# A change to a kernel

A Trainium2 kernel in Tile. Each change is traced through the code before it is run; then its result is given, and at the end why.

## The inputs

From the reference program:

~~~python
D_MODEL = 1024
BATCH = 1
SEQ = 1024
DEPTH = 1
MLA_HEADS = 8
MLA_Q_LORA = 256
MLA_KV_LORA = 128
MLA_NOPE_DIM = 64
MLA_ROPE_DIM = 32
MLA_V_DIM = 64
ROPE_THETA = 10000.0
Q_BLOCK = 128
SC_DIM = 256
SC_WIDTH = 3
SSD_HEADS = 4
SSD_HEAD_DIM = 64
SSD_GROUPS = 2
SSD_STATE = 128
SSD_CONV_WIDTH = 4
SSD_CHUNK = 128
FFN_DIM = 2816
FFN_CONV_WIDTH = 3
NORM_EPS = 1e-6
MLA_QK_DIM = MLA_NOPE_DIM + MLA_ROPE_DIM
MLA_OUT = MLA_HEADS * MLA_V_DIM
SSD_DIM = SSD_HEADS * SSD_HEAD_DIM
SSD_CONV_DIM = SSD_DIM + 2 * SSD_GROUPS * SSD_STATE
SSD_IN = SSD_DIM + SSD_CONV_DIM + SSD_HEADS
IN_WIDTHS = (MLA_Q_LORA, MLA_KV_LORA, MLA_ROPE_DIM, SC_DIM, SC_DIM, SC_DIM, SSD_IN)
IN_SPLITS = tuple(int(v) for v in np.cumsum(IN_WIDTHS)[:-1])
D_IN = sum(IN_WIDTHS)
D_MIX = MLA_OUT + SC_DIM + SSD_DIM
N_HEADS_A = 4
HEAD_DIM_A = 64
W_A = N_HEADS_A * 2 * HEAD_DIM_A
N_HEADS_B = 4
HEAD_DIM_B = D_MODEL // 8
W_B = N_HEADS_B * HEAD_DIM_B
CONV_W = 4
MLSTM_CHUNK = 64
EPS = 1e-6
def setup_inputs(seed=0):
    out = dict(first_inputs(seed))
    for name, value in second_inputs(seed + 1).items():
        if name != "x":
            out[name + "_2"] = value
    return out
def setup_inputs(seed=0):
    import zlib
    import numpy as np
    out = dict(_drawn_inputs(seed))
    spreads = {}
    factors = {'norm_ffn_pre': 2.82,
     'norm_ffn_post': 11.037,
     'mla_q_norm': 8.0,
     'mla_kv_norm': 8.0,
     'ssd_conv_b': 7.781,
     'ssd_dt_bias': 22.368,
     'ssd_norm': 30.112,
     'norm_a_2': 111.666,
     'norm_b_2': 96.828,
     'ssd_a_log': 8.0,
     'ffn_conv_b': 4.972,
     'norm_post_2': 13.955}
    for name, (base, spread) in spreads.items():
        noise = np.random.default_rng([zlib.crc32(name.encode()), seed]).standard_normal(out[name].shape)
        drawn = base * np.exp(spread * noise) if base else spread * noise
        out[name] = __import__('jax').numpy.asarray(drawn.astype(out[name].dtype))
    for name, factor in factors.items():
        out[name] = (out[name] * factor).astype(out[name].dtype)
    return out
~~~

## The kernel

This version passes the check below. Parts that the changes do not touch are left out, as marked.

~~~python
import itertools
import math
from contextlib import ExitStack
import numpy as np
import concourse.bass as bass
import concourse.tile as tile
from concourse import mybir
from concourse.masks import make_identity
from concourse._compat import with_exitstack
F32 = mybir.dt.float32
F32R = mybir.dt.float32r
BF16 = mybir.dt.bfloat16
I32 = mybir.dt.int32
# ... lines 14 to 16 left out
PSUM = bass.MemoryType.PSUM
P = 128
S = 1024
D = 1024
NT = 8
EPS = 1e-6
NEG = -1e30
# ... lines 24 to 30 stand in the diff
    cp = ctx.enter_context(tc.tile_pool(name="const", bufs=1))
    sm = ctx.enter_context(tc.tile_pool(name="small", bufs=6))
    wp = ctx.enter_context(tc.tile_pool(name="wts", bufs=6))
    ap = ctx.enter_context(tc.tile_pool(name="arena", bufs=33))
    dp = ctx.enter_context(tc.tile_pool(name="dram", bufs=1, space=bass.MemoryType.DRAM))
    uid = [0]
    def nm(s):
        uid[0] += 1
        return f"{s}_{uid[0]}"
    def act_tile(shape, s="t", dt=F32):
        return ap.tile(shape, dt, tag="a", name=nm(s))
    def ex_tile(shape, s="ex"):
        return ap.tile(shape, F32, tag="ex", name=nm(s), bufs=4)
    def pt_tile(shape, s="pT", dt=F32):
        return ap.tile(shape, dt, tag="pT", name=nm(s), bufs=5)
    def ss_tile(shape, s="ss"):
        return ap.tile(shape, F32, tag="ssw", name=nm(s), bufs=2)
    def small(n, s="s"):
        return sm.tile([P, n], F32, tag=f"s{n}", name=nm(s))
    def mm(o, l, r, start, stop):
        nc.tensor.matmul(o, l, r, start=start, stop=stop)
# ... lines 52 to 58 left out
    identb = cp.tile([P, P], BF16, name="identb")
# ... lines 60 to 62 left out
    def tri(name, dt, fill_base, step_x, step_y, op, fill):
        t = cp.tile([P, P], dt, name=name)
        nc.gpsimd.memset(t, fill_base)
        nc.gpsimd.affine_select(out=t, in_=t, pattern=[[step_y, P]], compare_op=op, fill=fill, base=0,
                                channel_multiplier=step_x)
        return t
    cmask = tri("cmask", BF16, 0.0, 1, -1, ALU.is_ge, NEG)
# ... lines 70 to 86 left out
        return wp.tile(shape, dt, tag="hl", name=nm(s))
    def raw_tile(shape):
        return wp.tile(shape, F32, tag="raw", name=nm("raw"), bufs=2)
# ... lines 90 to 92 left out
    def wunit(srcs, kt, n, arena=False):
        mk = act_tile if arena else hl_tile
        raw = raw_tile([P, kt, n])
# ... lines 96 to 103 left out
    class HT:
        def __init__(self):
            self.t = {}
        def put(self, hf, j):
            if (hf, j) not in self.t:
                self.t[hf, j] = (act_tile([P, 2, 512], "hh", F32R), act_tile([P, 2, 512], "hl", F32R))
# ... lines 110 to 114 left out
    def norm_stages(get, gain, H, mk=None, on_pool=0):
        st = {}
        def n1(t):
            xt = get(t)
            xn = (mk or ex_tile)([P, D], "xn")
            ss = small(1)
            nc.scalar.activation(out=xn, in_=xt, func=AF.Square, accum_out=ss)
# ... lines 122 to 128 stand in the diff
                nc.vector.scalar_tensor_tensor(out=xn, in0=xt, scalar=r, in1=gain, op0=ALU.mult, op1=ALU.mult)
        def n3(t):
            hf, o = t // 4, (t % 4) * P
            xn = st.pop(t)[1]
            if callable(H):
                return H(t, xn)
            for q in range(2):
# ... lines 136 to 138 left out
                for j in range(2):
                    hi, lo = H.put(hf, 2 * q + j)
                    nc.scalar.copy(hi[:, :, o:o + P], pt[:, 2 * j:2 * j + 2, :])
                    nc.vector.tensor_tensor(out=lo[:, :, o:o + P], in0=pt[:, 2 * j:2 * j + 2, :],
                                            in1=hi[:, :, o:o + P].bitcast(F32), op=ALU.subtract)
        return n1, n2, n3
    def p_tr(shape=None):
        return ps.tile(shape or [P, 512], F32, tag="tp", name=nm("tp"), bufs=2)
    hooks = []
    def halfway():
        if hooks:
            hooks.pop()()
    def fm_mm(pt, w, H, kt):
        hi, lo = w
        for hf in range(2):
# ... lines 154 to 160 left out
    def tm_mm(o, units, H, t, some=range(8)):
        hf, c = t // 4, (t % 4) * P
        ks = []
# ... lines 164 to 172 left out
    class Pairs:
# ... lines 174 to 186 left out
                r = act_tile([P, 8, P], "raw")
# ... lines 188 to 219 left out
        def pieces(self, pt):
# ... lines 221 to 238 left out
            add = lambda o, x: nc.vector.tensor_tensor(out=o, in0=pt, in1=x, op=ALU.add)
# ... lines 240 to 250 left out
            else:
                add(f(1, 0), f(1, 0))
                add(f(7, 1), f(7, 1))
                t_ = u.pop((p, 1))
# ... lines 255 to 260 left out
        def result(self, p, which):
            return self.u.pop((p, (3, 7)[which]))
        def run(self, ps, done, also={}):
            due = []
            while self.done < len(self.seq):
                p, n = self.step(ps.tile([P, 512], F32, tag="m", name=nm("m")))
                if due:
                    due.pop(0)()
# ... lines 269 to 274 left out
    def tm_weights(w, cols, kc, arena=False):
        units = []
        n = sum(c1 - c0 for c0, c1 in cols)
        k = 0
        while k < 8:
            kk = min(kc, 8 - k)
            units.append(wunit([w[k * P:(k + kk) * P, c0:c1] for c0, c1 in cols], kk, n, arena))
            k += kk
        return units
# ... lines 284 to 298 stand in the diff
        nc.vector.tensor_scalar(out=nb, in0=mx[:, 0:1], scalar1=mx[:, 1:2] if n > 512 else -scale, scalar2=-scale if n > 512 else None,
                                op0=ALU.max if n > 512 else ALU.mult, **({"op1": ALU.mult} if n > 512 else {}))
        st[key] = (pts, nb)
    def soft_exp(st, key, ex, scale):
        pts, nb = st[key]
        sums = small(2, "sum")
        for i, (pt, b, w) in enumerate(pts):
            nc.scalar.activation(out=ex[:, b:b + w], in_=pt[:, 0:w], func=AF.Exp, scale=scale, bias=nb, accum_out=sums[:, i:i + 1])
        st[key] = (ex, sums, len(pts))
    def soft_rs(st, key):
        ex, sums, m = st[key]
# ... lines 310 to 314 left out
    c1 = ExitStack()
    cp1 = c1.enter_context(tc.tile_pool(name="const1", bufs=1))
    feat = cp.tile([P, 14 * 8 + 4 * 44], F32, name="feat")
    with tc.tile_pool(name="psA", bufs=3, space=PSUM) as ps:
# ... lines 319 to 368 left out
        ang, rn, tt, c_tm, s_tm, ns_tm = [trig[:, i] for i in range(6)]
# ... lines 370 to 384 left out
        def a_nm(t):
# ... lines 386 to 389 left out
            ct, st, nst = c_tm[:, t, :], s_tm[:, t, :], ns_tm[:, t, :]
# ... lines 391 to 398 left out
        def a_tr(t):
# ... lines 400 to 410 left out
            c0 = t * P
# ... lines 412 to 414 left out
        def rotary():
# ... lines 416 to 426 left out
            nc.vector.tensor_scalar(out=rn, in0=rn, scalar1=12582912.0, scalar2=None, op0=ALU.subtract)
# ... lines 428 to 437 left out
            nc.scalar.activation(out=tt, in_=ang, func=AF.Abs)
            nc.vector.tensor_scalar(out=tt, in0=tt, scalar1=-1.0, scalar2=math.pi / 2, op0=ALU.mult, op1=ALU.add)
            nc.scalar.activation(out=c_tm, in_=tt, func=AF.Sin)
        def rotary_q():
            cst = ss_tile([P, 8, P], "cst")
            nc.vector.memset(cst[:, :, 0:64], 0.0)
            nc.vector.tensor_copy(cst[:, :, 64:80], c_tm)
# ... lines 445 to 450 stand in the diff
            nc.vector.tensor_copy(CS[64:128, :], pt[64:128, :])
        def params():
            rows = tmp_tile([8, 8, P], "rows")
            rows2 = tmp_tile([8, 6, P], "rows2")
            rows3 = tmp_tile([44, 4, P], "rows3")
            nc.gpsimd.memset(rows, 0.0)
            nc.gpsimd.memset(rows2, 0.0)
            dq = nc.sync
            dq.dma_start(out=rows[:8, 0:4, :], in_=A["conv_qk_2"][0].rearrange("w (m p) -> m w p", p=P))
            dq.dma_start(out=rows[:6, 4:8, :], in_=A["ssd_conv_w"][0].rearrange("w (m p) -> m w p", p=P))
            dq.dma_start(out=rows2[:6, 0:1, :], in_=A["ssd_conv_b"].rearrange("w (m p) -> m w p", p=P))
            dq.dma_start(out=rows2[:2, 1:4, :], in_=A["sc_conv_w"][0].rearrange("w (m p) -> m w p", p=P))
            dq.dma_start(out=rows2[:4, 4:5, :], in_=A["norm_a_2"].rearrange("w (m p) -> m w p", p=P))
            dq.dma_start(out=rows2[:4, 5:6, :], in_=A["norm_b_2"].rearrange("w (m p) -> m w p", p=P))
            dq.dma_start(out=rows3[:44, 0:3, :], in_=A["ffn_conv_w"][0].rearrange("w (m p) -> m w p", p=P))
            dq.dma_start(out=rows3[:44, 3:4, :], in_=A["ffn_conv_b"].rearrange("w (m p) -> m w p", p=P))
            pt = ps.tile([P, 1024], F32, tag="p2", name="featp")
            spec = [(rows, i) for i in range(8)] + [(rows2, i) for i in range(6)]
            for i, (r, j) in enumerate(spec):
                nc.tensor.transpose(out=pt[:, i * 8:i * 8 + 8], in_=r[:, j, :], identity=ident[:8, :8])
            nc.vector.tensor_copy(feat[:, 0:112], pt[:, 0:112])
            pt = p_tr()
            for j in range(4):
# ... lines 474 to 481 stand in the diff
        zs = [act_tile([P, 4, 256], "zs") for _ in range(2)]
        def z_mm(t):
            pt = ps.tile([P, 1024], F32, tag="p2", name=nm("pz"))
            tm_mm(pt[:, :256], uz, H1, t)
            nc.scalar.activation(out=zs[t // 4][:, t % 4, :], in_=pt[:, :256], func=AF.Silu)
        def skip0(f):
            return lambda t: f(t) if t else None
        def ahead(t):
            if t + 4 < NT:
# ... lines 491 to 509 stand in the diff
            mix[j] = [act_tile([P, 2, 512], "mix") for _ in range(2)]
        mix_alloc(2)
        mix_alloc(3)
        ahead_w = {}
        def prefetch(c0):
            ahead_w[c0] = wunit([w_in[:, c0:c0 + P]], 8, P)
        def fm_unit(w, c0, H):
            u = ahead_w.pop(c0)
# ... lines 518 to 520 left out
        def conv_taps(acc, src, wf, width, m):
            for d in range(1, width):
                nc.vector.scalar_tensor_tensor(out=acc[:, d:S], in0=src[:, 0:S - d], scalar=wf(width - 1 - d, m),
                                               in1=acc[:, d:S], op0=ALU.mult, op1=ALU.add)
        xbc = [None] * 6
        ss_tag = ["tp", 2]
        def p_ss():
            return ps.tile([P, 512], F32, tag=ss_tag[0], name=nm("ss"), bufs=ss_tag[1])
# ... lines 529 to 603 left out
        def s_d(i):
# ... lines 605 to 617 left out
            for e in range(2):
# ... lines 619 to 622 left out
                st = pc[:, 3 * P + e * 64:3 * P + (e + 1) * 64]
# ... lines 624 to 701 left out
        V, qk, ktl = [], {}, []
        def project_v(j):
            V.append(act_tile([P, 2, 512], "V"))
            for i, o in enumerate(p_halves()):
                t = 2 * j + i
                th, tl = ckT[0][:, t * P:(t + 1) * P], ckT[1][:, t * P:(t + 1) * P]
                mm(o, th, kvh[:, 1, :], True, False)
                mm(o, th, kvl[:, 1, :], False, False)
                mm(o, tl, kvh[:, 1, :], False, True)
                nc.scalar.copy(V[j][:, i, :], o)
        def project_k(pr):
            if pr < 2:
                ktl.append([act_tile([P, S], "k") for _ in range(2)])
                for k2 in ktl[pr]:
                    nc.scalar.copy(k2[64:96, :], CS[32:64, :])
                    nc.vector.tensor_copy(k2[96:128, :], CS[32:64, :])
            k2 = ktl[pr % 2]
            qk[pr] = ([], k2)
            wh, wl = kvh[:, 0, pr * P:(pr + 1) * P], kvl[:, 0, pr * P:(pr + 1) * P]
            for hf, o in enumerate(p_halves()):
                c = slice(hf * 512, (hf + 1) * 512)
                mm(o, wh, ckT[0][:, c], True, False)
                mm(o, wh, ckT[1][:, c], False, False)
                mm(o, wl, ckT[0][:, c], False, True)
                nc.scalar.copy(k2[0][0:64, c], o[0:64])
                nc.vector.tensor_copy(k2[1][0:64, c], o[64:128])
        def project_q(pr, e):
            q2 = act_tile([P, S], "q")
            h = 2 * pr + e
            hi, lo = uq[h // 4]
            for hf, o in enumerate(p_halves()):
                c = slice(hf * 512, (hf + 1) * 512)
                for k in range(2):
                    wh, wl = hi[:, k, h % 4, :], lo[:, k, h % 4, :]
                    rh, rl = cqT[hf][0][:, k, :], cqT[hf][1][:, k, :]
                    mm(o, wh, rh, k == 0, False)
                    mm(o, wh, rl, False, False)
                    mm(o, wl, rh, False, k == 1)
                nc.scalar.copy(q2[0:64, c], o[0:64])
                nc.vector.tensor_tensor(out=q2[64:128, c], in0=o[64:128], in1=CS[64:128, c], op=ALU.mult)
            qk[pr][0].append(q2)
# ... lines 743 to 748 left out
        for q in range(ns):
            fast = q < NQ
            t0 = 2 * q if fast else 2 * NQ + 4 * (q - NQ)
            st = 1 if fast else 2
            t1 = t0 + st
            t2 = t0 + 2 * st
# ... lines 755 to 761 left out
            if q >= 8:
                for j, f in enumerate((s_e, s_f, s_g)):
                    at_turn(t2 + 1 + j, 0, f, q - 8)
        cols = [1440 + m * P for m in (0, 2, 4, 1, 3, 5)] + [c0 + i * P for i in range(2) for c0 in (672, 928, 416)]
        prefetch(cols[0])
        prefetch(cols[1])
        for n_, m in enumerate((0, 2, 4)):
            prefetch(cols[n_ + 2])
            xbc_unit(m)
# ... lines 771 to 778 stand in the diff
            if n_ == 6:
                kvh, kvl = load_kv()
            turn(2 * n_, 0)
            turn(2 * n_, 1)
            hooks.append(lambda: (turn(2 * n_ + 1, 0), turn(2 * n_ + 1, 1)))
# ... lines 784 to 787 left out
    with ExitStack() as ph:
        ps = ph.enter_context(tc.tile_pool(name="psB", bufs=2, space=PSUM, reuse_waits="tile"))
        def p_tp():
            return ps.tile([P, 512], F32, tag="tp", name=nm("tp"), bufs=2)
        def p_av():
            return ps.tile([P, 512], F32, tag="av", name=nm("av"), bufs=1)
        order = [7, 0, 6, 1, 5, 2, 4, 3]
        asteps = [(pr, qt) for pr in range(4) for qt in order]
        at = {}
# ... lines 797 to 803 stand in the diff
            n = (asteps[i][1] + 1) * P
            for e in range(2):
                ex, rs = soft_rs(at, (i, e))
                nc.gpsimd.tensor_scalar(out=ex[:, :n], in0=ex[:, :n], scalar1=rs, scalar2=1.0, op0=ALU.mult, op1=ALU.mult)
        def a_tp(i, e):
            pr, qt = asteps[i]
            ex = at.pop((i, e))[0]
            tl = []
            for b in range(0, qt + 1, 4):
                w = min(4, qt + 1 - b)
# ... lines 814 to 816 left out
                pT = pt_tile([P, 4, P])
                eng = nc.scalar.copy if e == 0 else nc.vector.tensor_copy
                eng(pT[:, 0:w, :], tp[:, :w * P].rearrange("p (a b) -> p a b", b=P))
                tl.append(pT)
            at[i, e, "T"] = tl
        def a_av(i):
            pr, qt = asteps[i]
            pav = p_av()
            for k in range(qt + 1):
# ... lines 826 to 829 left out
        def a_out(i):
            pr, qt = asteps[i]
# ... lines 832 to 865 left out
    with ExitStack() as ph:
        ps = ph.enter_context(tc.tile_pool(name="psC", bufs=3, space=PSUM, reuse_waits="tile"))
# ... lines 868 to 871 left out
        def out_proj(mixed, uo, gain, src, dst, extra, order, late=()):
            st = {}
# ... lines 874 to 922 left out
        def to_blocks(t, xn):
            c = slice((t % 4) * P, (t % 4 + 1) * P)
            pts = []
# ... lines 926 to 948 left out
        def blocks(c):
            f = lambda key, j: [x.bitcast(F32)[:, :, c] for x in HB[key, j]]
            tt = lambda eng, o, x, y, op: eng.tensor_tensor(out=o, in0=x, in1=y, op=op)
# ... lines 952 to 972 left out
    with ExitStack() as ph:
        ps = ph.enter_context(tc.tile_pool(name="psU", bufs=8, space=PSUM, reuse_waits="tile"))
# ... lines 975 to 991 left out
    with ExitStack() as ph:
        ps = ph.enter_context(tc.tile_pool(name="psF", bufs=6, space=PSUM, reuse_waits="tile"))
        KH = 11
        groups = [(2 * i, min(2, KH - 2 * i)) for i in range(6)]
        gq = {}
        def load_g(key, i):
            hf, kh = divmod(key, 2)
            k0, n = groups[i]
            t_ = pt_tile([P, 1, 512], "g") if n == 1 else act_tile([P, 2, 512], "g") if key != 3 else (ex_tile if i < 4 else ss_tile)([P, 2, 512], "g")
# ... lines 1001 to 1003 left out
        def w_block(q, kh, n, i):
            k0, m = groups[i]
            t_ = (raw_tile if q in (2, 3) else lambda shape: act_tile(shape, "raw"))([P, m, 512])
# ... lines 1007 to 1009 left out
        def tt(eng, o, x, y, op=ALU.add):
            eng.tensor_tensor(out=o, in0=x, in1=y, op=op)
# ... lines 1012 to 1020 left out
        def operands(q, i):
# ... lines 1022 to 1025 left out
            else:
# ... lines 1027 to 1029 left out
                elif q == 6:
                    tt(nc.gpsimd, l, l, gq[A11, i], SUB)
                elif q == 3:
                    tt(nc.gpsimd, l, l, gq[A21, i], SUB)
            b11, b12, b21, b22 = [wb.pop((q, i, kh, c), None) for kh in range(2) for c in range(2)]
            if q == 7:
                tt(nc.vector, b22, b22, b12, SUB)
            elif q in (4, 5, 6):
                tt(nc.gpsimd if q == 4 else nc.vector, b12, b12, b11, SUB)
                if q != 5:
                    tt(nc.vector if q == 4 else nc.gpsimd, b22, b22, b12, SUB)
                if q == 4:
                    tt(nc.gpsimd, b21, b21, b22, SUB)
            r = {1: b11, 2: b21, 3: b22, 4: b21, 5: b12, 6: b22, 7: b22}[q]
            parts = []
            for x, mk in ((l, lambda: act_tile([P, n, 512], "g", F32R)), (r, lambda: hl_tile([P, n, 512]))):
                hi, lo = mk(), mk()
                nc.scalar.copy(hi, x)
                tt(nc.vector, lo, x, hi.bitcast(F32), SUB)
                parts += [hi, lo]
            return parts
        yq = {}
        def y_tiles(q):
# ... lines 1053 to 1074 stand in the diff
            nc.sync.dma_start(out=xt, in_=x1d[t * P:(t + 1) * P, :])
            o = ex_tile([P, D], "xo")
            ss = small(2)
            for n in range(2):
# ... lines 1079 to 1081 left out
        def f_2(t, g1):
            xt, o, r, ys = fin[t]
            for n in range(2):
                c = slice(n * 512, (n + 1) * 512)
# ... lines 1086 to 1094 left out
        def finish(s_, t0, every):
            for lag, f in FIN[::-1]:
                t, r = divmod(s_ - lag, every)
                if r == 0 and 0 <= t < 4:
                    f(t0 + t)
# ... lines 1100 to 1105 stand in the diff
            ready[x] = operands(*x)
        for n_, (q, i) in enumerate(dorder):
            if n_ + LOAD < len(dorder):
                loads(*dorder[n_ + LOAD])
            if n_ + 2 < len(dorder):
# ... lines 1111 to 1128 stand in the diff
                    def n1d(t):
# ... lines 1130 to 1137 stand in the diff
    oad, yad = [[dp.tile([P, S], F32, name=f"{n}{h}") for h in range(4)] for n in ("oad", "yad")]
    vd, od = [[dp.tile([S, 256], F32, name=f"{n}{pr}") for pr in range(2)] for n in ("vd", "od")]
    qkd = [dp.tile([P, 4, S], F32, name=f"qkd{pr}") for pr in range(2)]
    zbd = [dp.tile([P, 2, S], F32, name=f"zbd{pr}") for pr in range(2)]
    gd2 = {n: [dp.tile([P, S], F32, name=f"{n}{d}") for d in range(8)] for n in ("ga", "gb")}
    c2 = ExitStack()
    cp2 = c2.enter_context(tc.tile_pool(name="const2", bufs=1, reuse_waits="tile"))
    with ExitStack() as ph:
        ps = ph.enter_context(tc.tile_pool(name="psD", bufs=2, space=PSUM, reuse_waits="tile"))
        def p_tp():
            return ps.tile([P, 512], F32, tag="tp", name=nm("tp"), bufs=2)
        def p_pj():
            return ps.tile([P, 512], F32, tag="pj", name=nm("pj"), bufs=pj_bufs[0])
        pj_bufs = [1]
        sc_bufs[0] = 5
        def unit_half(o, w, hf, ks=range(8)):
            hi, lo = w
            for k in ks:
# ... lines 1156 to 1164 stand in the diff
                        if k == 7:
                            sink(hf, o)
                        yield
            return lambda: wunit([w2[:, c0:c0 + P]], 8, P), run
        def tm_job(c0, sink):
            def run(u):
                for t in range(NT):
                    o = p_sc()
                    for k in range(0, 8, 2):
                        tm_mm(o[:, 0:256], u, H3, t, (k, k + 1))
                        if k == 6:
                            sink(t, o)
                        yield
            return lambda: tm_weights(w2, [(c0, c0 + 256)], 4), run
        def jobs(js):
            nxt = js[0][0]()
            for i, (_, run) in enumerate(js):
                cur = nxt
                if i + 1 < len(js):
                    nxt = js[i + 1][0]()
                yield from run(cur)
        p_tp()
        bc2 = ss_tile([P, 1024], "bc2")
        bcast(A["lambda_qk_2"].rearrange("o a b -> o (a b)"), 256, bc2[:, 0:256])
        bcast(A["b_if_2"], 8, bc2[:, 256:264])
# ... lines 1190 to 1195 left out
        nc.vector.tensor_tensor(out=lam[:, 2:3], in0=lam[:, 1:2], in1=lam[:, 0:1], op=ALU.subtract)
        nc.vector.tensor_scalar(out=lam[:, 2:3], in0=lam[:, 2:3], scalar1=-LAM0, scalar2=None, op0=ALU.add)
        nlam = lam[:, 2:3]
        na8 = cp2.tile([P, 4], F32, name="na8")
# ... lines 1200 to 1219 stand in the diff
        m2T = lf
        C = cp2.tile([P, 2, 129], F32, name="ml_C")
        Cf = C.rearrange("p a b -> p (a b)")
        gA, gB, u1, u2 = t32("ml_gA", P, 32), Cf[0:32, 0:P], Cf[:, P:P + 32], Cf[:, P + 32:P + 64]
        ends, rowE, rowM, mcol, mb, nsel = t32("ml_ends", 2, 32), t32("ml_rowE", 64, 1), t32("ml_rowM", 72, 1), t32("ml_mcol", 1, 32), t32("ml_mb", 68), t32("ml_nsel", 32, 32)
        M2 = []
        def ml_gates():
# ... lines 1227 to 1229 left out
            nc.scalar.activation(out=lf, in_=lf, func=AF.Exp, scale=-1.0)
            yield
            log1p(lf, u1, u2, w_)
            nc.vector.scalar_tensor_tensor(out=v8(lf), in0=fg, scalar=0.0, in1=v8(lf), op0=ALU.min, op1=ALU.subtract)
# ... lines 1234 to 1237 left out
            nc.vector.tensor_tensor(out=v8(w_), in0=ig, in1=v8(bT), op=ALU.subtract)
# ... lines 1239 to 1266 left out
            M2.append(b_)
# ... lines 1268 to 1277 left out
            nc.vector.tensor_tensor(out=win, in0=mbc, in1=m2T, op=ALU.subtract)
            nc.vector.tensor_tensor(out=enm, in0=bT, in1=m2T, op=ALU.add)
            nc.vector.tensor_tensor(out=wk, in0=w_, in1=mlb, op=ALU.subtract)
            nc.vector.tensor_tensor(out=dec, in0=mbc, in1=mlb, op=ALU.subtract)
            nc.scalar.activation(out=win, in_=win, func=AF.Exp)
            nc.scalar.activation(out=enm, in_=enm, func=AF.Exp, scale=-1.0)
            nc.scalar.activation(out=wk, in_=wk, func=AF.Exp)
# ... lines 1285 to 1305 stand in the diff
                nc.scalar.copy(v, o[:, 0:256])
                nc.sync.dma_start(out=dst[t * P:(t + 1) * P, :], in_=v)
            return f
        gts = cp2.tile([P, 8, 8], F32, name="gts")
        VA = {}
        def project_va(j, t):
            n = 264 if j == 0 else 256
            if t // 2 not in VA:
                VA[t // 2] = act_tile([P, 2, 512], "va")
            pt = p_sc()
            tm_mm(pt[:, :n], uv[j], H3, t)
            nc.scalar.copy(VA[t // 2][:, t % 2, j * 256:(j + 1) * 256], pt[:, 0:256])
# ... lines 1318 to 1345 stand in the diff
            n = (dsteps[i][1] + 1) * P
            e0, r0 = soft_rs(dt_, (i, 0))
            nc.gpsimd.tensor_scalar(out=e0[:, :n], in0=e0[:, :n], scalar1=r0, scalar2=1.0, op0=ALU.mult, op1=ALU.mult)
            e1, r1 = soft_rs(dt_, (i, 1))
            nc.vector.tensor_tensor(out=r1, in0=r1, in1=nlam, op=ALU.mult)
            nc.vector.scalar_tensor_tensor(out=e0[:, :n], in0=e1[:, :n], scalar=r1, in1=e0[:, :n], op0=ALU.mult, op1=ALU.add)
            dt_[i, "p"] = e0
        def d_tp(i):
            qt = dsteps[i][1]
            pp = dt_.pop((i, "p"))
            tl = []
            for b in range(0, qt + 1, 4):
                w = min(4, qt + 1 - b)
# ... lines 1359 to 1361 left out
                pT = pt_tile([P, 4, P])
                nc.scalar.copy(pT[:, 0:w, :], tp[:, :w * P].rearrange("p (a b) -> p a b", b=P))
                tl.append(pT)
            dt_[i, "T"] = tl
        def d_av(i):
            h, qt = dsteps[i]
            tl = dt_.pop((i, "T"))
            pav = p_pj()
            for k in range(qt + 1):
                mm(pav[:, 0:P], tl[k // 4][:, k % 4, :], VA[k // 2][:, k % 2, h * P:(h + 1) * P], k == 0, k == qt)
            dt_[i, "o"] = pav
        def d_sq(i):
            pav = dt_[i, "o"]
            on = sm.tile([P, P], F32, tag="on", name=nm("on"), bufs=2)
            ss = small(1)
            nc.scalar.activation(out=on, in_=pav[:, 0:P], func=AF.Square, accum_out=ss)
            dt_[i, "o"] = (pav, on, rstd_of(ss, 1, 1.0 / P))
        def d_on(i):
            pav, on, r = dt_[i, "o"]
            nc.vector.tensor_scalar(out=on, in0=pav[:, 0:P], scalar1=r, scalar2=None, op0=ALU.mult)
            dt_[i, "o"] = on
        def d_out(i):
            h, qt = dsteps[i]
            tp = p_tp()
            nc.tensor.transpose(out=tp[:, 0:P], in_=dt_.pop((i, "o")), identity=ident)
            nc.vector.tensor_scalar(out=oaT[h][:, qt * P:(qt + 1) * P], in0=tp[:, 0:P], scalar1=na8[:, h:h + 1], scalar2=None, op0=ALU.mult)
        nd = len(dsteps)
# ... lines 1389 to 1395 stand in the diff
        tt = lambda eng, o, x, y, op: eng.tensor_tensor(out=o, in0=x, in1=y, op=op)
        ADD, SUB = ALU.add, ALU.subtract
        def parts(key, j):
            return [x.bitcast(F32) for x in (H3.t[1, j] if key == "12" else B[key, j])]
        def block_of(key, j, x):
            hi, lo = B[key, j] = (act_tile([P, 2, 512], "hh", F32R), act_tile([P, 2, 512], "hl", F32R))
            nc.scalar.copy(hi, x)
            nc.vector.tensor_tensor(out=lo, in0=x, in1=hi.bitcast(F32), op=SUB)
        R = []
        def block_T3():
            for j in range(2):
                (h, l), (h2, l2) = parts("22", j), parts("12", j)
                R.append(raw_tile([P, 2, 512]))
                tt(nc.gpsimd, R[j], h, h2, SUB)
                yield
                tt(nc.gpsimd, R[j], R[j], l, ADD)
                yield
                tt(nc.gpsimd, R[j], R[j], l2, SUB)
                block_of("T3", j, R[j])
                yield
        def block_T2():
            for j in range(2):
                h, l = parts("11", j)
                tt(nc.gpsimd, R[j], R[j], h, ADD)
# ... lines 1420 to 1423 left out
        def blocks_T14():
            for j in range(2):
                (h, l), t_ = parts("22", j), act_tile([P, 2, 512], "T1")
                tt(nc.vector, t_, h, R[j], SUB)
                tt(nc.vector, t_, t_, l, ADD)
                (h, l) = parts("21", j)
                tt(nc.gpsimd, R[j], h, R[j], SUB)
                tt(nc.gpsimd, R[j], R[j], l, ADD)
                block_of("T4", j, R[j])
                block_of("T1", j, t_)
        zcols = [(b_ + i * (P if d == 512 else 256), b_ + i * (P if d == 512 else 256) + d) for (n, i) in zkinds for b_, d in (zbase[n],)]
        Sp = []
        def place(p, n):
            if p == 0:
                if not Sp:
                    Sp.extend(hl_tile([P, 2, 4, P], "S", F32) for _ in range(2))
                i = ("S1", "S2", "S3", "S4").index(n)
                return Sp[i // 2][:, i % 2]
            return act_tile([P, 4, P], "S1") if (p, n) == (1, "S1") else None
        zu = Pairs(w2, zcols, B, place, ((1, 2), (3, 7), (6,), (4,), (5,)))
        zu.hold = 2
        def first_products():
            zu.load(1)
            zu.hold = 6
# ... lines 1448 to 1460 stand in the diff
                n_ = rate[i // 8] if i < nd else DR
                for _ in range(n_ * (j + 1) // 4 - n_ * j // 4):
                    next(fill, None)
# ... lines 1464 to 1496 left out
        for _ in fill:
            pass
        zu.hold = len(zu.seq)
        for _ in tq:
# ... lines 1501 to 1503 left out
    def fetch(br, i, hf):
        if (br, i) not in mw:
            mw[br, i] = wunit([A[("w_a_2", "w_b_2")[br]][0][:, i * 256:(i + 1) * 256]], 4, 256, br == 1 and i > 0)
        if (br, i, hf) not in mgate:
            t_ = mgate[br, i, hf] = act_tile([P, 2, 512], "sg")
# ... lines 1509 to 1511 left out
    def load_ya():
        for hf in range(2):
            for j in range(2):
                t_ = ya[hf, j] = act_tile([P, 2, 512], "ya")
# ... lines 1516 to 1518 left out
        for (hf, j), t_ in ya.items():
            split(t_, *Y[0].put(hf, j))
    ld = {}
    def m_load(pr, c):
        cs = slice(c * P, (c + 1) * P)
        qk = pt_tile([P, 4, P], "qk")
# ... lines 1525 to 1536 left out
    with ExitStack() as ph:
        ps = ph.enter_context(tc.tile_pool(name="psH", bufs=8, space=PSUM, reuse_waits="tile"))
        def act_store(p, which, func, dst):
            def f():
                t_ = zu.result(p, which)
                nc.scalar.activation(out=t_, in_=t_, func=func)
                nc.sync.dma_start(out=dst, in_=t_)
            return f
        def conv_store(p, which, m, dst):
            def f():
                t_ = zu.result(p, which)
                a = zu.u_tile("acc")
                nc.scalar.activation(out=a, in_=t_, func=AF.Identity, scale=f_qk(3, m))
                conv_taps(a, t_, f_qk, 4, m)
                nc.scalar.activation(out=a, in_=a, func=AF.Silu)
                nc.sync.dma_start(out=dst, in_=a)
            return f
        def gate_store(p, which, h):
            def f():
                t_ = zu.result(p, which)
                o = zu.u_tile("oa")
                nc.sync.dma_start(out=o, in_=oad[h])
                nc.scalar.activation(out=t_, in_=t_, func=AF.Silu)
                nc.gpsimd.tensor_tensor(out=t_, in0=t_, in1=o, op=ALU.mult)
                nc.sync.dma_start(out=yad[h], in_=t_)
# ... lines 1562 to 1574 left out
    with ExitStack() as ph:
        ps = ph.enter_context(tc.tile_pool(name="psG", bufs=2, space=PSUM, reuse_waits="tile"))
# ... lines 1577 to 1601 left out
        fill = merge([(0, i, hf) for i in range(4) for hf in range(2)] + [(1, i, 0) for i in range(4)], p_sc)
# ... lines 1603 to 1605 left out
        st = {}
# ... lines 1607 to 1618 left out
        def s1(pr, c):
            qk, vz = ld[pr, c]
# ... lines 1621 to 1636 left out
        def s2(pr, c):
            ws, Sm, kw = st[pr, c]
            qk, vz = ld[pr, c]
# ... lines 1640 to 1681 left out
        def s3(pr, c):
            ws, nd = st.pop((pr, c))
            _, vz = ld.pop((pr, c))
# ... lines 1685 to 1701 left out
        for _ in fill:
            pass
    c2.close()
    with ExitStack() as ph:
        ps = ph.enter_context(tc.tile_pool(name="psE", bufs=2, space=PSUM, reuse_waits="tile"))
        def p_half():
            return ps.tile([P, 512], F32, tag="mh", name=nm("mh"), bufs=4)
        uo2 = load_out("w_out_2", 2)
        g_o2 = gain_tile("norm_post_2")
        for _ in merge([(1, i, 1) for i in range(4)], p_half):
            pass
# ... lines 1713 to 1720 left out
def kernel(**inputs):
# ... lines 1722 to 1724 left out
    arrays, args = {}, {}
    for name in _INS:
        a = np.ascontiguousarray(inputs[name])
# ... lines 1728 to 1734 stand in the diff
~~~

## The check

Each version is built for the chip and then run in the instruction-level simulator with its race detector on. The run must end, and the outputs must be finite and agree with the reference within bounds. A version can fail by a data race, a semaphore race, a deadlock, NaN or inf, wrong values, a read of memory that it has not written, or a refusal by the build. The simulator fills memory that was never written with NaN and refuses most reads of bytes that still belong to an earlier tile. Tile gives a tile its slot at its first write; tiles of one tag take their slots in the order in which the code first writes them, while other ready work may be reordered; a deadlock over slots is found when the kernel is built. The race detector takes semaphore waits and drains, with what follows from them, as order. Queue order serves between TensorE's matmuls and transposes, except in the row-tile case below; on another engine it does not order a compute instruction's write after an earlier compute instruction's read, whatever the distance. It also counts as data races, when nothing orders them, two engines on one PSUM bank and 32-partition quadrant, reads included; two matmuls from different row tiles of one tiling mode into one bank and quadrant; and two Pool instructions in which different Q7 cores both read or both write the same 16 partitions, the cores being counted from each operand's start partition. A wait on an engine's compute instruction covers its earlier compute instructions. Most reads of SBUF or PSUM bytes last written under another tensor's name are refused, padding included.

## Change 1, to the kernel above

~~~diff
--- before.py
+++ after.py
@@ -24,7 +24,7 @@
 MLA_SCALE = 96.0 ** -0.5
 INV_FREQ = [float(v) for v in (1.0 / np.power(np.float64(10000.0), np.arange(0, 32, 2) / 32.0)).astype(np.float32)]
 @with_exitstack
-def tile_two_blocks(ctx: ExitStack, tc: tile.TileContext, A: dict, out: bass.AP):
+def tile_two_blocks(ctx: ExitStack, tc: tile.TileContext, A: dict, out: bass.AP, upto="all", dbg=None):
     nc = tc.nc
     x_in = A["x"][0]
     out2 = out[0]
@@ -122,7 +122,7 @@
             st[t] = (xt, xn, rstd_of(ss, 1, 1.0 / D))
         def n2(t):
             xt, xn, r = st[t]
-            if 0 < t < on_pool:
+            if 2 < t < on_pool:
                 nc.scalar.mul(xn, xt, r)
                 nc.gpsimd.tensor_tensor(out=xn, in0=xn, in1=gain, op=ALU.mult)
             else:
@@ -284,15 +284,17 @@
     sc_bufs = [4]
     def p_sc():
         return ps.tile([P, 512], F32, tag="sc", name=nm("sc"), bufs=sc_bufs[0])
-    def soft_scores(st, key, q, k, n, scale):
+    def soft_scores(st, key, products, n, scale, least=P):
         pts, mx = [], small(2, "mx")
         for b in range(0, n, 512):
             w = min(512, n - b)
-            last = b + w == n
+            c = max(w, least)
             pt = p_sc()
-            mm(pt[:, 0:w], q, k[:, b:b + w], True, not last)
-            if last:
-                mm(pt[:, w - P:w], identb, cmask, False, True)
+            qk = products(b)
+            for i, (q, k) in enumerate(qk):
+                mm(pt[:, 0:c], q, k[:, 0:c], i == 0, i == len(qk) - 1 and (i > 0 or b + w < n))
+                if i == 0 and b + w == n:
+                    mm(pt[:, w - P:w], identb, cmask, False, len(qk) == 1)
             nc.vector.tensor_reduce(out=mx[:, b // 512:b // 512 + 1], in_=pt[:, 0:w], axis=AX.X, op=ALU.max)
             pts.append((pt, b, w))
         nb = small(1, "nb")
@@ -445,6 +447,8 @@
             nc.vector.tensor_copy(cst[:, :, 80:96], c_tm)
             nc.vector.tensor_copy(cst[:, :, 96:112], ns_tm)
             nc.vector.tensor_copy(cst[:, :, 112:128], s_tm)
+            return cst
+        def rotary_t(cst):
             pt = ps.tile([P, 1024], F32, tag="p2", name="csp")
             for t in range(NT):
                 nc.tensor.transpose(out=pt[:, t * P:(t + 1) * P], in_=cst[:, t, :], identity=ident)
@@ -474,8 +478,8 @@
                 nc.tensor.transpose(out=pt[:, j * 44:j * 44 + 44], in_=rows3[:44, j, :], identity=ident[:44, :44])
             nc.vector.tensor_copy(feat[:, 112:112 + 176], pt[:, :176])
         uA = []
-        def split_uA():
-            for k in range(4):
+        def split_uA(ks):
+            for k in ks:
                 uA.append((act_tile([P, 2, 420], "uAh", F32R), act_tile([P, 2, 420], "uAl", F32R)))
                 nc.scalar.copy(uA[k][0], raws[k])
                 (nc.gpsimd if k % 2 else nc.vector).tensor_tensor(out=uA[k][1], in0=raws[k], in1=uA[k][0].bitcast(F32), op=ALU.subtract)
@@ -491,19 +495,22 @@
                 load_x(t + 4)
             if t == 1:
                 uz.extend(tm_weights(w_in, [(1184, 1440)], 4))
+            if t == 4:
+                rot.append(rotary_q())
             if t == 5:
-                rotary_q()
+                rotary_t(rot[0])
             if t == 7:
                 params()
         n1(0)
         n2(0)
+        split_uA(range(2))
         n3(0)
-        split_uA()
+        split_uA(range(2, 4))
         rotary()
         n1 = skip0(n1)
         n2 = skip0(n2)
         n3 = skip0(n3)
-        uz = []
+        uz, rot = [], []
         pipeline(NT, [(3, a_nm), (0, n1), (1, n2), (1, n3), (2, a_mm), (1, ahead), (2, a_sq), (3, a_tr), (3, z_mm)])
         mix = {}
         def mix_alloc(j):
@@ -771,8 +778,8 @@
         ssd_gates()
         sc_gen = short_conv()
         dense = [lambda m=m: xbc_unit(m) for m in (1, 3, 5)] + [lambda: next(sc_gen) for _ in range(6)]
-        dense += [lambda: (project_v(0), project_v(1), halfway(), project_v(2), project_v(3)),
-                  lambda: (project_k(0), project_q(0, 0), halfway(), project_q(0, 1))]
+        dense += [lambda: (project_k(0), project_q(0, 0), halfway(), project_q(0, 1)),
+                  lambda: (project_v(0), project_v(1), halfway(), project_v(2), project_v(3))]
         for n_, f in enumerate(dense):
             if n_ < 7:
                 prefetch(cols[n_ + 5])
@@ -797,7 +804,7 @@
         def a_scores(i, e):
             pr, qt = asteps[i]
             q2, k2 = qk[pr]
-            soft_scores(at, (i, e), q2[e][:, qt * P:(qt + 1) * P], k2[e], (qt + 1) * P, MLA_SCALE)
+            soft_scores(at, (i, e), lambda b: [(q2[e][:, qt * P:(qt + 1) * P], k2[e][:, b:b + 512])], (qt + 1) * P, MLA_SCALE)
         def a_exp(i, e):
             soft_exp(at, (i, e), ex_tile([P, S]), MLA_SCALE)
         def a_norm(i):
@@ -1053,22 +1060,21 @@
             ts_ = [act_tile([P, 2, 512], "y") for _ in range(2)]
             yq[q] = [ts_[t // 2][:, t % 2, :] for t in range(4)]
             return yq[q]
-        def rows_of(q, pts):
+        def rows_of(q, t, pt):
             c = yq.get
-            for t in range(4):
-                if q in (1, 4, 7, 5):
-                    nc.scalar.copy((c(q) or y_tiles(q))[t], pts[t])
-                elif q == 2:
-                    tt(nc.vector, c(1)[t], pts[t], c(1)[t])
-                elif q == 3:
-                    tt(nc.vector, c(5)[t], pts[t], c(5)[t])
-                else:
-                    u2 = pt_tile([P, 512], "u2")
-                    tt(nc.vector, u2, pts[t], c(1)[t])
-                    tt(nc.gpsimd, c(7)[t], c(7)[t], u2)
-                    tt(nc.vector, c(4)[t], c(4)[t], c(7)[t])
-                    tt(nc.gpsimd, c(7)[t], c(7)[t], c(5)[t])
-                    tt(nc.gpsimd, c(5)[t], c(5)[t], u2)
+            if q in (1, 4, 7, 5):
+                nc.scalar.copy((c(q) or y_tiles(q))[t], pt)
+            elif q == 2:
+                tt(nc.vector, c(1)[t], pt, c(1)[t])
+            elif q == 3:
+                tt(nc.vector, c(5)[t], pt, c(5)[t])
+            else:
+                u2 = pt_tile([P, 512], "u2")
+                tt(nc.vector, u2, pt, c(1)[t])
+                tt(nc.gpsimd, c(7)[t], c(7)[t], u2)
+                tt(nc.vector, c(4)[t], c(4)[t], c(7)[t])
+                tt(nc.gpsimd, c(7)[t], c(7)[t], c(5)[t])
+                tt(nc.gpsimd, c(5)[t], c(5)[t], u2)
         fin = {}
         def f_1(t, ys, g1):
             xt = ex_tile([P, D], "xr")
@@ -1100,6 +1106,7 @@
         dorder = [(q, i) for q in (1, 4, 7, 5, 6, 2, 3) for i in range(6)]
         ready = {}
         LOAD = 5
+        G = 2
         for x in dorder[:LOAD]:
             loads(*x)
         for x in dorder[:2]:
@@ -1111,18 +1118,26 @@
                 ready[dorder[n_ + 2]] = operands(*dorder[n_ + 2])
             if i == 0:
                 pts = [ps.tile([P, 512], F32, tag="acc", name=nm("acc")) for _ in range(4)]
-            lh, ll, rh, rl = ready.pop((q, i))
-            for k in range(groups[i][1]):
-                for t in range(4):
-                    c = slice(t * P, (t + 1) * P)
-                    first, last = i == 0 and k == 0, i == 5
-                    mm(pts[t], lh[:, k, c], rh[:, k, :], first, False)
-                    mm(pts[t], lh[:, k, c], rl[:, k, :], False, False)
-                    mm(pts[t], ll[:, k, c], rh[:, k, :], False, last)
+            by_token = q == 3 and i >= 6 - G
+            if q in (2, 3):
+                finish((6 if q == 3 else 0) + i - 1, 4, 2)
             if n_ == len(dorder) - 2:
                 uv = [tm_weights(w2, [(1024, 1280), (4608, 4616)], 3), tm_weights(w2, [(1280, 1536)], 4, arena=True)]
+            if by_token and i < 5:
+                continue
+            some = [(j, k) for j in (range(6 - G, 6) if by_token else (i,)) for k in range(groups[j][1])]
+            for t, (j, k) in ([(t, x) for t in range(4) for x in some] if by_token else [(t, x) for x in some for t in range(4)]):
+                lh, ll, rh, rl = ready[q, j]
+                c = slice(t * P, (t + 1) * P)
+                mm(pts[t], lh[:, k, c], rh[:, k, :], (j, k) == (0, 0), False)
+                mm(pts[t], lh[:, k, c], rl[:, k, :], False, False)
+                mm(pts[t], ll[:, k, c], rh[:, k, :], False, j == 5)
+                if by_token and (j, k) == some[-1]:
+                    rows_of(q, t, pts[t])
+                    finish(t, 0, 1)
             if i == 5:
-                rows_of(q, pts)
+                for t in range(0 if q == 3 else 4):
+                    rows_of(q, t, pts[t])
                 if q == 6:
                     gains += [gain_tile("norm_ffn_post", ss_tile), gain_tile("norm_pre_2", ss_tile)]
                     n1_, n2_, n3_ = norm_stages(lambda t: fin[t], gains[1], H3)
@@ -1130,8 +1145,6 @@
                         n1_(t)
                         nc.scalar.dma_start(out=x2d[t * P:(t + 1) * P, :], in_=fin[t])
                     norm += [n1d, n2_, n3_]
-            if q in (2, 3):
-                finish((6 if q == 3 else 0) + i, 4, 2)
     LAM0 = 0.8 - 0.6 * math.exp(-0.0)
     KS = 128.0 ** -0.5
     oaT = []
@@ -1156,9 +1169,9 @@
                 mm(o, hi[:, k, :], H3.hi(hf, k), k == 0, False)
                 mm(o, hi[:, k, :], H3.lo(hf, k), False, False)
                 mm(o, lo[:, k, :], H3.hi(hf, k), False, k == 7)
-        def fm_job(c0, sink):
+        def fm_job(c0, sink, halves=(0, 1)):
             def run(u):
-                for hf in range(2):
+                for hf in halves:
                     o = p_sc()
                     for k in range(8):
                         unit_half(o, u, hf, (k,))
@@ -1200,20 +1213,26 @@
         nc.vector.tensor_scalar(out=na8, in0=feat[:, 96:100], scalar1=1.0 - LAM0, scalar2=None, op0=ALU.mult)
         zkinds = [("za", i) for i in range(2)] + [("qk", h) for h in range(4)] + [("zb", i) for i in range(2)] + [(n, i) for n in ("ga", "gb") for i in range(4)]
         zbase = {"za": (1536, P), "qk": (2048, 512), "zb": (4096, P), "ga": (4616, P), "gb": (5640, P)}
-        seqi = act_tile([P, S], "seqi", I32)
-        nc.gpsimd.iota(seqi, pattern=[[1, S]], base=0, channel_multiplier=0)
-        seqf = act_tile([P, S], "seqf")
-        nc.vector.tensor_copy(seqf, seqi)
-        bufs = []
-        def qk_tiles():
-            qA, qB, kA, kB = [act_tile([P, S], "dqk") for _ in range(4)]
-            for tl, (z0, r0, r1) in ((qA, (64, 64, 96)), (qB, (0, 0, 32)), (kA, (64, 64, 96)), (kB, (0, 0, 32))):
-                nc.gpsimd.memset(tl[z0:z0 + 64, :], 0.0)
-                if tl is qA or tl is qB:
-                    nc.vector.tensor_copy(tl[r0:r0 + 1, :], seqf[r0:r0 + 1, :])
-                    nc.gpsimd.memset(tl[r1:r1 + 1, :], 1.0)
-            bufs.append((qA, qB, kA, kB))
-        qk_tiles()
+        QH, KH = {}, {}
+        ROWS = ((slice(0, 64), slice(64, 128), 64), (slice(64, 128), slice(0, 64), 0))
+        def dqk_tile(rows):
+            t_ = act_tile([P, 2, 512], "dqk", F32R)
+            if rows:
+                for e, (_, o, _) in enumerate(ROWS):
+                    nc.gpsimd.memset(t_.bitcast(F32)[o, e, :], 0.0)
+            return t_
+        def dqk_tiles():
+            seqi = act_tile([P, S], "seqi", I32)
+            nc.gpsimd.iota(seqi, pattern=[[1, S]], base=0, channel_multiplier=0)
+            for hf in range(2):
+                QH[hf] = [dqk_tile(i) for i in range(2)]
+                for i in range(2 - hf):
+                    t_ = KH[hf, i] = [dqk_tile(j) for j in range(2)]
+                    for e, (_, _, z) in enumerate(ROWS):
+                        nc.vector.tensor_copy(t_[1][z:z + 1, e, :], seqi[z:z + 1, hf * 512:(hf + 1) * 512])
+                        nc.gpsimd.memset(t_[1].bitcast(F32)[z + 32:z + 33, e, :], 1.0)
+            KH[1, 1] = KH[1, 0]
+        dqk_tiles()
         def t32(name, n=32, p=P):
             return cp2.tile([p, n], F32, name=name)
         lf, w_, bT, win, enm, wk, dec = [t32(f"ml_{i}") for i in range(7)]
@@ -1285,21 +1304,25 @@
             nc.scalar.activation(out=dec, in_=dec, func=AF.Exp)
             nc.vector.tensor_scalar(out=wk, in0=wk, scalar1=KS, scalar2=None, op0=ALU.mult)
             nc.vector.tensor_scalar(out=nsel, in0=ident[0:32, 0:32], scalar1=-1.0, scalar2=None, op0=ALU.mult)
-        def diff_sinks(h):
-            qA, qB, kA, kB = bufs[h % 2]
+        def q_sink(h):
             sl8 = 8.0 * 2.0 ** (-2.0 * (h + 1))
-            for tl, r0, r1 in ((kA, 64, 96), (kB, 0, 32)):
-                nc.gpsimd.memset(tl[r0:r0 + 1, :], -sl8)
-                nc.gpsimd.tensor_scalar(out=tl[r1:r1 + 1, :], in0=seqf[r1:r1 + 1, :], scalar1=sl8, scalar2=1.0, op0=ALU.mult, op1=ALU.mult)
-            def sink(a, b):
-                def f(hf, o):
-                    c = slice(hf * 512, (hf + 1) * 512)
-                    nc.scalar.copy(a[0:64, c], o[0:64])
-                    nc.vector.tensor_copy(b[64:128, c], o[64:128])
-                return f
-            return sink(qA, qB), sink(kA, kB)
-        def diff_qk(h):
-            return [fm_job(c0 + h * P, f) for c0, f in zip((0, 512), diff_sinks(h))]
+            def f(hf, o):
+                q1, q2 = QH[hf]
+                for e, (v, u, z) in enumerate(ROWS):
+                    nc.scalar.copy(q1[v, e, :], o[v])
+                    nc.vector.tensor_tensor(out=q1[u, e, :], in0=o[v], in1=q1[v, e, :].bitcast(F32), op=ALU.subtract)
+                    nc.gpsimd.tensor_copy(q2[v, e, :], q1[v, e, :].bitcast(F32))
+                    nc.gpsimd.memset(q2.bitcast(F32)[z:z + 1, e, :], sl8)
+                    nc.gpsimd.tensor_scalar(out=q2[z + 32:z + 33, e, :], in0=KH[hf, 0][1].bitcast(F32)[z:z + 1, e, :], scalar1=-sl8, scalar2=1.0, op0=ALU.mult, op1=ALU.mult)
+            return f
+        def k_sink(h):
+            def f(hf, o):
+                k1, k2 = KH[hf, h % 2]
+                for e, (v, u, _) in enumerate(ROWS):
+                    nc.scalar.copy(k1[v, e, :], o[v])
+                    nc.vector.tensor_tensor(out=k2[v, e, :], in0=o[v], in1=k1[v, e, :].bitcast(F32), op=ALU.subtract)
+                    nc.scalar.copy(k1[u, e, :], o[v])
+            return f
         def keep_rows(dst):
             def f(t, o):
                 v = act_tile([P, 256], "vo")
@@ -1318,28 +1341,25 @@
             if j == 0:
                 nc.vector.tensor_tensor(out=gts[:, t, :], in0=pt[:, 256:264], in1=bc2[:, 256:264], op=ALU.add)
         for i in range(8):
-            finish(i, 0, 1)
+            if i < 5:
+                finish(4 + i, 0, 1)
             project_va(i // 4, 4 + i % 4)
         first_units = [wunit([w2[:, c0:c0 + P]], 8, P, True) for c0 in (0, 512)]
-        first_sinks = diff_sinks(0)
         def half_units(hf):
-            for w, sink in zip(first_units, first_sinks):
+            for w, sink in zip(first_units, (q_sink(0), k_sink(0))):
                 o = p_sc()
                 unit_half(o, w, hf)
                 sink(hf, o)
         half_units(1)
-        finish(8, 0, 1)
         for i in range(8):
             project_va(i // 4, i % 4)
         half_units(0)
-        qk_tiles()
-        dsteps = [(h, qt) for h in range(4) for qt in order]
+        dsteps = [(h, qt) for h in range(4) for qt in (7, 4, 6, 5, 3, 0, 2, 1)]
         dt_ = {}
         def d_scores(i, e):
             h, qt = dsteps[i]
-            qA, qB, kA, kB = bufs[h % 2]
-            q, k = ((qA, kA), (qB, kB))[e]
-            soft_scores(dt_, (i, e), q[:, qt * P:(qt + 1) * P], k, (qt + 1) * P, 0.125)
+            c = slice(qt % 4 * P, (qt % 4 + 1) * P)
+            soft_scores(dt_, (i, e), lambda b: [(q[:, e, c], k[:, e, :]) for q, k in zip(QH[qt // 4], KH[b // 512, h % 2])], (qt + 1) * P, 0.125, 256)
         def d_exp(i, e):
             soft_exp(dt_, (i, e), ex_tile([P, S], "dex") if e == 0 else ss_tile([P, S], "dex"), 0.125)
         def d_comb(i):
@@ -1389,7 +1409,10 @@
         mg_ = ml_gates()
         vo = [[keep_rows(vd[pr]) for pr in range(2)], [keep_rows(od[pr]) for pr in range(2)]]
         vo_jobs = [lambda c0=c0, pr=pr, n=n: [tm_job(c0 + pr * 256, vo[n][pr])] for n, c0 in enumerate((3072, 3584)) for pr in range(2)]
-        heads = [lambda h=h: diff_qk(h + 1) + vo_jobs[h]() for h in range(3)] + [vo_jobs[3]]
+        heads = []
+        for h in range(3):
+            heads += vo_jobs[h]() + [fm_job(512 + (h + 1) * P, k_sink(h + 1)), fm_job((h + 1) * P, q_sink(h + 1), (1, 0))]
+        heads += vo_jobs[3]()
         rate = [8, 8, 8, 4]
         DR, T0, NP, HI = 3, 24, 8, 32
         B = {(key, j): H3.t[hf, q + j] for key, hf, q in (("11", 0, 0), ("21", 0, 2), ("22", 1, 2)) for j in range(2)}
@@ -1448,13 +1471,10 @@
             for _ in range(NP):
                 yield from zu.pieces(p_sc())
         tq = itertools.chain(block_T3(), block_T2())
-        fill = iter(())
+        fill = jobs(heads)
         for i in range(nd + 4):
             if i < nd and i % 8 == 0:
                 oaT.append(act_tile([P, S], "oaT"))
-                for _ in fill:
-                    pass
-                fill = jobs(heads[i // 8]())
                 if i == 24:
                     fill = itertools.chain(fill, first_products())
             def adv(j):
@@ -1728,7 +1748,7 @@
         arrays[f"in_{name}_dram"] = a
         args[name] = nc.dram_tensor(f"in_{name}_dram", a.shape, mybir.dt.from_np(a.dtype), kind="ExternalInput").ap()
     out = nc.dram_tensor("out_0_dram", (1, S, D), F32, kind="ExternalOutput").ap()
-    with tile.TileContext(nc, schedule_with_timeline_sim=True) as tc:
+    with tile.TileContext(nc) as tc:
         tile_two_blocks(tc, args, out)
     r = _run(nc, [arrays], core_ids=[0])
     return r.results[0]["out_0_dram"]
~~~

### Trace

1. Hunks in order.
- Signature gains unused `upto`, `dbg`. `n2` tests `2 < t < on_pool`.
- `soft_scores` takes a list of products and widens to `c = max(w, least)` columns of tag `sc`.
- `rotary_q` splits off `rotary_t`; `split_uA` is called in two halves; `rot` is added.
- Dense jobs `project_k/q` and `project_v` swap places.
- `rows_of` works per token. The last two groups of q=3 run token by token, and `finish` moves to the start of the iteration with `i - 1`.
- `fm_job` gains `halves`. The `dqk` tiles (tag `a`) become F32R pairs `QH`, `KH`, with sinks `q_sink`, `k_sink`.
- `finish` and `dsteps` are reordered, `half_units` takes the new sinks, and `heads` becomes one job list without drains.
- `schedule_with_timeline_sim=True` goes.

2. `soft_scores` in the first attention: `products` gives one pair, `k2[e][:, b:b+512]`, with `least=P`, so c = w. For qt=7, b=0 has stop = `(i > 0 or b + w < n)` = True; at b=512 the mask matmul stops with `len(qk) == 1`. This matches the old flags.
With two products (diff heads) and qt=0, c=256 and w=128: the first matmul starts, the mask adds to columns 0:128, the second stops. K columns 128:256 are written by the sink of the whole half. The reduction reads only `pt[:, 0:w]`.

3. Rotary and `split_uA`: `rot` is bound in `uz, rot = [], []` before `pipeline` runs `ahead`. The entry is appended at t == 4 and read at t == 5. The four `uA` entries exist before `rotary()`. The lines in between are partly left out; nothing printed conflicts.

4. Algebra of the diff heads. For e=0, v=0:64, u=64:128, z=64. `q1` = hi over lo; `k1` = hi over hi; `q2` = hi, then row 64 = sl8 and row 96 = -sl8·seq; `k2` = lo, then row 64 = seq and row 96 = 1. The sum is hi·hi + lo·hi + hi·lo + sl8·(k−q), the old bias. Remaining rows are zeroed by `memset(t_.bitcast(F32)[o, e, :], 0.0)`. Integers to 1023 times a power of two are exact. Each vector subtract has one PSUM and one SBUF input, both starting at v, as VectorE requires.

5. Can a sink overwrite Q or K still in use? Each of the first three heads has 32 yields for `tm_job`, 16 for K and 16 for Q, with `rate` 8 over eight steps. K half 1 lands at yield 48 (step 5), while half-1 scores are steps 0..3 (qt 7,4,6,5), so sharing `KH[1, 1] = KH[1, 0]` holds. Q half 1 lands at yield 56 and half 0 at yield 64, the end of step 7. The exact place of the scores inside a step is left out.

6. Weights in tag `hl`, 6 slots: a `tm_job` unit is 4 tiles plus a prefetched K unit of 2, giving 6; K 2 + Q 2; Q 2 + next `tm` 4 = 6. That fits.

7. The `finish` move. Formerly s ran 0..11 over q=2 and q=3; now `(6 if q == 3 else 0) + i - 1` runs -1..10. The call s=11 is gone. For token 7 (t=3, every=2) s=11 serves a lag of 5. Is there such a lag? The definition of `FIN` is left out. The other call sites end at s=8 = 3+5 (the separate old `finish(8, 0, 1)`, and the new guard `if i < 5`), which fits a lag of 5. If so, the last stage of token 7 never runs and `project_va` reads unwritten H3 columns. This cannot be settled from the printed lines.

8. Tag `a` has 33 slots (`bufs=33`, unchanged). Old phase D: H3 has 2 halves × 4 × (hi, lo) = 16. `uv[1]` is `arena=True` with kc=4: two units × (hi, lo) = 4. `seqf` 1, `dqk` 4, VA[2], VA[3] 2, `first_units` 4: 31. VA[0], VA[1] make 33, exactly full. The second `qk_tiles()` came after `uv[1]` and `first_units` were finished.

9. New phase D, counting slots at first write. `QH` makes 4 tiles and `KH` 4 + 2. `dqk_tile(0)` has no memset, so at `dqk_tiles()` only the second tile of each pair is written: 2 + 3 = 5. `seqi` is released after its copies. Then H3 16 + `uv[1]` 4 + 5 + VA[2..3] 2 + `first_units` 4 = 31. `half_units(1)` first writes `QH[1][0]` and `KH[1,0][0]`: 33. The loop `project_va(i // 4, i % 4)` next needs VA[0] and VA[1]: 34 and 35.

10. Can anything be released before VA[0] is written? H3 is read by later jobs and by `B`. Q, K and VA[2..3] feed the heads. `first_units` is read again by `half_units(0)`; `uv[1]` by `project_va(1, 0..3)`. Those matmuls need only PSUM, so could they run ahead?
The copy of (0,0) out of its `sc` tile waits for VA[0]. Tag `sc` has `sc_bufs[0] = 5`. The order is (0,0),(0,1),(0,2),(0,3),(1,0), then full. `uv[1]` needs three more `sc` tiles, and `half_units(0)` comes after all eight. The `sc` tiles are freed by copies into VA[0] and VA[1], which have no slot. The circle closes.

11. Could an earlier tile count be smaller? The hi and lo of `wunit` sit in left-out lines, but `hi, lo = w` and `mk = act_tile if arena else hl_tile` point to two arena tiles per unit, and the old sum then equals 33 exactly. The y tiles of the FFN are gone by then, so they only help the count.

12. By-token part of q=3: `ready` keeps (3,4) and (3,5). `hl` holds groups 3, 4, 5 = 6 as before; `uv` waits for them, and those matmuls depend on nothing in `uv`. No cycle there.

13. Weighing: the slot cycle in tag `a` holds for any order of ready work, because both tags are filled in code order, and the build meets it first. The possibly lost stage of token 7 would only be seen at run time. The forecast is a deadlock over slots, found at build; the remaining doubt is in the left-out body of `wunit`.

Verdict before the run: it deadlocks (chance of passing: 22 in 100).

### Result

The version deadlocked.

~~~text
DeadlockException: Deadlock detected!
Tile va_2203_11313 (needed by I-11339, InstTensorCopy from kernel.py::1340) is waiting for a slot of tag 'a' of pool 'arena' (bufs=33); all of that tag's slots are held by dqk_2154_10874, dqk_2156_10878, dqk_2158_10886, dqk_2159_10893, dqk_2160_10894, dqk_2161_10897, dqk_2162_10898, hh_2060_10403, hh_2062_10407, hh_2065_10416, hh_2067_10420, hh_2164_10926, hh_2166_10930, hh_2169_10939, hh_2171_10943, hl_2061_10404, hl_2063_10408, hl_2066_10417, hl_2068_10421, hl_2165_10927, hl_2167_10931, hl_2170_10940, hl_2172_10944, va_2176_10958, va_2186_11058, whi_2121_10687, whi_2124_10693, whi_2196_11237 [cut]
Tile sc_2210_11449 (needed by I-11450, InstMatmult from kernel.py::51) is waiting for a slot of tag 'sc' of pool 'psD' (bufs=5); all of that tag's slots are held by sc_2204_11314, sc_2205_11341, sc_2207_11369, sc_2208_11396, sc_2209_11423.
Tile whi_2324_12083 (needed by I-12085, InstTensorCopy from kernel.py::91) is waiting for a slot of tag 'hl' of pool 'wts' (bufs=6); all of that tag's slots are held by whi_2223_11612, whi_2226_11618, whi_2229_11624, wlo_2224_11613, wlo_2227_11619, wlo_2230_11625.
Tile raw_2371_12279 (needed by I-12280, InstDMACopy from kernel.py::99) is waiting for a slot of tag 'raw' of pool 'wts' (bufs=2); all of that tag's slots are held by raw_2323_12081, raw_2368_12273.
If the tiles on a line above must be live at the same time, raise bufs= for their tag or give some of them another tag.
  line 1751, in kernel: with tile.TileContext(nc) as tc:
~~~

## Trying a fix

Step 9 found it: `va_2203_11313` (VA[0]) waits on tag `a`, 33 held, and the `sc` line is step 10's other half. The list is cut, but shows seven `dqk` tiles. VA[0] and VA[1] need 35, so two slots must go; half 0's three row tiles can wait until `half_units(0)`. The same budget later makes `vo` the 34th beside three `oaT`, if all three are live then. Separately, step 7's lost `finish(11, 4, 2)` likely carries token 7's last stage.

~~~diff
--- before.py
+++ after.py
@@ -1126,4 +1126,6 @@
             if by_token and i < 5:
                 continue
+            if by_token:
+                finish(11, 4, 2)
             some = [(j, k) for j in (range(6 - G, 6) if by_token else (i,)) for k in range(groups[j][1])]
             for t, (j, k) in ([(t, x) for t in range(4) for x in some] if by_token else [(t, x) for x in some for t in range(4)]):
@@ -1222,8 +1224,8 @@
                     nc.gpsimd.memset(t_.bitcast(F32)[o, e, :], 0.0)
             return t_
-        def dqk_tiles():
+        def dqk_tiles(halves):
             seqi = act_tile([P, S], "seqi", I32)
             nc.gpsimd.iota(seqi, pattern=[[1, S]], base=0, channel_multiplier=0)
-            for hf in range(2):
+            for hf in halves:
                 QH[hf] = [dqk_tile(i) for i in range(2)]
                 for i in range(2 - hf):
@@ -1233,5 +1235,5 @@
                         nc.gpsimd.memset(t_[1].bitcast(F32)[z + 32:z + 33, e, :], 1.0)
             KH[1, 1] = KH[1, 0]
-        dqk_tiles()
+        dqk_tiles((1,))
         def t32(name, n=32, p=P):
             return cp2.tile([p, n], F32, name=name)
@@ -1326,5 +1328,5 @@
         def keep_rows(dst):
             def f(t, o):
-                v = act_tile([P, 256], "vo")
+                v = pt_tile([P, 256], "vo")
                 nc.scalar.copy(v, o[:, 0:256])
                 nc.sync.dma_start(out=dst[t * P:(t + 1) * P, :], in_=v)
@@ -1354,4 +1356,5 @@
         for i in range(8):
             project_va(i // 4, i % 4)
+        dqk_tiles((0,))
         half_units(0)
         dsteps = [(h, qt) for h in range(4) for qt in (7, 4, 6, 5, 3, 0, 2, 1)]
~~~

At VA[1] tag `a` now holds H3 16, `uv[1]` 4, `dqk` 4, `first_units` 4 and VA 4: 32. After `uv[1]` is released, half 0 brings it to 33. Head 2 needs at most 16 + 10 + 4 + 3 = 33, with `vo` in a `pT` slot of 2 KiB. If `FIN` has no lag 5, the added call does nothing. Risks are the pressure on five `pT` slots, the left-out block products after step 24, and faults in the new sinks that the deadlock hid. Chance of passing: 62 in 100.

The patched version passed the check.

The run confirms that the deadlock is gone; the patched version was not run on a chip. The patch cures the fault: VA[0] and VA[1] now find slots. Half 0's setup comes later, with a second `iota` of `seqi`. By the same count, moving `half_units(1)` behind the second VA loop would also fit, at 33; that was not run. The moved `vo` and the added `finish(11, 4, 2)` were guesses at left-out lines, neither tested alone, so "later makes `vo` the 34th" is not shown.

## Why change 1 failed

The rule is in the check: tiles of one tag are first written in code order, so a tile that waits for a slot cannot be passed over. The readers that would free slots of tag `a` need tiles of tag `sc`, and all five of those wait for copies into VA[0] and VA[1]. Before the change the tag was exactly full at this point, and the second `qk_tiles()` stood behind the last reads of `uv[1]` and `first_units`. No tile up to and including VA[1] had to wait for a release that stood behind it. The change put seven `dqk` tiles where `seqf` and four `dqk` tiles had stood, so VA[0] and VA[1] became the 34th and 35th of 33.

On a chip. The build stops while the instructions are being ordered, so no program exists and nothing reaches a chip.

The trace in hindsight. The trace's forecast of a deadlock was right. Steps 9 and 10 decided it, and both hold. In step 4, "as VectorE requires" says too much: the Trainium skill's VectorE and PSUM pages ask for one start quadrant only of two SBUF inputs, and allow at most one PSUM input; nothing here turns on it. Step 11's two tiles per unit was inferred from left-out lines; the printed `whi` names and the total of 33 agree with it. Step 7 guessed a lag of 5 in the left-out `FIN`. The patched version supplies the call that was lost, so its pass does not settle whether token 7's last stage needed it. Step 5 left the place of the scores open; the patched version leaves the bodies of `q_sink` and `k_sink` and the order of `dsteps` as they were, and it passed.

To carry over. When a change adds tiles to a shared tag, or keeps its tiles live longer, count the slots at each first write in code order, early memsets included. Where the count passes the number of slots, check whether the release that is needed waits, directly or through another tag, on the tile that asks for the slot or on one written after it.
